# A change to a kernel

A Trainium2 kernel in raw Bass. Each change is traced through the code before it is run; then its result is given, and at the end why.

## The inputs

From the reference program:

~~~python
D_MODEL = 1024
BATCH = 1
SEQ = 1024
DEPTH = 1
DEC_BATCH = 8
DEC_SEQ = 4
PAST_LEN = 4096
PAGE_SIZE = 128
N_HEADS = 16
HEAD_DIM = D_MODEL // N_HEADS
N_KV_HEADS = 4
GQA_GROUP = N_HEADS // N_KV_HEADS
WINDOW = 128
ATTN_BLOCK = WINDOW
ROPE_THETA = 10000.0
NEG_INF = -1e30
LRU_WIDTH = D_MODEL
LRU_BLOCKS = 16
LRU_BLOCK_W = LRU_WIDTH // LRU_BLOCKS
CONV_WIDTH = 4
LRU_C = 8.0
N_GROUPS = 4
EXPERTS_PER_GROUP = 8
N_EXPERTS = N_GROUPS * EXPERTS_PER_GROUP
TOP_K = 2
D_EXPERT = D_MODEL // 2
MOE_BLOCK = 128
NORM_EPS = 1e-6
Q_DIM = N_HEADS * HEAD_DIM
KV_DIM = N_KV_HEADS * HEAD_DIM
IN_DIM = Q_DIM + 2 * KV_DIM + 2 * LRU_WIDTH + 2 * D_MODEL
kernel_name = 'hybrid_swa_rglru_hmoe_decode_step'
~~~

The reference program's inputs, by name, type and shape:

~~~text
x_prompt: float32 [1, 1024, 1024]
x_sample: float32 [8, 4, 1024]
cache_k_win: float32 [1, 8, 128, 4, 64]
cache_v_win: float32 [1, 8, 128, 4, 64]
state_conv: float32 [1, 8, 3, 1024]
state_h: float32 [1, 8, 1024]
c_prompt: float32 [1, 1024]
c_sample: float32 [8, 1024]
w_ada: float32 [1, 1024, 6144]
b_ada: float32 [1, 6144]
g_pre_mix: float32 [1, 1024]
g_post_mix: float32 [1, 1024]
g_pre_ffn: float32 [1, 1024]
g_post_ffn: float32 [1, 1024]
w_in: float32 [1, 1024, 5632]
sinks: float32 [1, 16]
w_conv: float32 [1, 4, 1024]
b_conv: float32 [1, 1024]
w_lru_a: float32 [1, 16, 64, 64]
b_lru_a: float32 [1, 1024]
w_lru_x: float32 [1, 16, 64, 64]
b_lru_x: float32 [1, 1024]
lru_lambda: float32 [1, 1024]
w_attn_branch: float32 [1, 1024, 1024]
w_lru_branch: float32 [1, 1024, 1024]
w_out: float32 [1, 1024, 1024]
w_router_group: float32 [1, 1024, 4]
b_router_group: float32 [1, 4]
w_router_expert: float32 [1, 1024, 32]
b_router_expert: float32 [1, 32]
w_exp_gate: float32 [1, 32, 1024, 512]
w_exp_up: float32 [1, 32, 1024, 512]
w_exp_down: float32 [1, 32, 512, 1024]
~~~

## The kernel

This version passes the check below. Parts that the changes do not touch are left out, as marked.

~~~python
from contextlib import ExitStack
from functools import lru_cache
import numpy as np
import concourse.bass as bass
from concourse import mybir
from concourse.alu_op_type import AluOpType as ALU
F32 = mybir.dt.float32
F32R = mybir.dt.float32r
BF16 = mybir.dt.bfloat16
I32 = mybir.dt.int32
U32 = mybir.dt.uint32
ACT = mybir.ActivationFunctionType
AX_X = mybir.AxisListType.X
P = 128
D = 1024
# ... lines 16 to 37 left out
PLANE = 2048
SPARE = (2 * PLANE, 2 * PLANE + 32)
# ... lines 40 to 56 left out
RAW, UP = 5, 3
# ... lines 58 to 75 left out
ROUNDS = len(QUARTERS) // LANES
assert CAPS[TAIL] == LANES and len(QUARTERS) == ROUNDS * LANES
MAXOV = worst_overflow()
MAXB = ROUNDS + 1 + MAXOV
OVJ = (TOK + P - 1) // P
LATE = ROUNDS % 2
# ... lines 82 to 89 left out
def expert_loads():
    when = {"gate": lambda n: (LAST[n] - 1, 1), "up": lambda n: (LAST[n], 0), "down": lambda n: (LAST[n], 2)}
    first = [(n, kind) for n in range(SETS) for kind in ("gate", "up", "down")]
    later = [(when[kind](n - SETS), n, kind) for n in range(SETS, TAIL) for kind in ("gate", "up", "down")]
    return first + [(n, kind) for _, n, kind in sorted(later, key=lambda t: t[:2])]
# ... lines 95 to 118 left out
class Chain:
# ... lines 120 to 128 left out
    def leave(self, trips):
        assert self.n == self.per, (self.n, self.per)
        self.base, self.n = self.start, self.kept + trips * self.per
def build(nc, I, O):
    ctx = ExitStack()
    with ctx:
# ... lines 135 to 253 left out
        h2T = at("h2T", [P, KC, P], 2 * big + (RAW - 1 + UP) * KC * P)
        h2Tb = at("h2Tb", [P, KC, P], 2 * big)
# ... lines 256 to 275 left out
        slot_from = keep("slot_from", [P, MAXB + 2], I32)
        slot_to = keep("slot_to", [P, MAXB], I32)
# ... lines 278 to 287 left out
        wsl = keep("wsl", [P, MAXB + 1])
        wcur = keep("wcur", [P, 1])
        tpid = keep("tpid", [P, 2, TILES * 2], BF16)
        most = keep("most", [P, MAXB], BF16)
# ... lines 292 to 298 left out
        xT2 = [at(f"xT2_{s}", [P, KC, P], e0 + (4 + s) * D) for s in range(2)]
# ... lines 300 to 349 left out
        ohblk = rtm("ohblk", [P, TK, MAXB], BF16)
        rhs2 = rtm("rhs2", [P, TK, 2, MAXB], BF16)
        slf = rtm("slf", [P, MAXB])
        cmpb = rtm("cmpb", [P, MAXOV, NE])
        rhs3 = rtm("rhs3", [P, TK, 3, MAXB], BF16)
# ... lines 355 to 359 left out
        ps = ctx.enter_context(nc.psum_tensor("ps", [P, 8, 512], F32))
# ... lines 361 to 404 left out
        lg_done, lg_kept = sem("lg_done"), sem("lg_kept")
        rt_ready, rt_pe, rt_exp, tables = sem("rt_ready"), sem("rt_pe"), sem("rt_exp"), sem("tables")
        srt_ready, srt_pe = sem("srt_ready"), sem("srt_pe")
        ld_g, ld_u, ld_d = [[sem(f"ld_{n}{s}") for s in range(SETS)] for n in "gud"]
        idx_ready, xg_ready, xg_used = sem("idx_ready"), [sem("xg_ready0"), sem("xg_ready1")], sem("xg_used")
        x_low_half, x_high_half = sem("x_low_half"), sem("x_high_half")
# ... lines 411 to 457 left out
        def _(sp):
# ... lines 459 to 478 left out
            def h_store(k):
                for dram, part in zip(hp_dram, (hp_up, hp_low)):
                    sp.dma_start(dram[:, k, :], part[:, k, :].bitcast(F32)).then_inc(st_h, 16)
# ... lines 482 to 535 left out
            def load_weights(key):
                n = STEP[key]
                kind, g, o = key
# ... lines 539 to 541 left out
                if kind == "out":
# ... lines 543 to 546 left out
                else:
                    sp.dma_start(wraw[n % RAW][:, :, :], I[f"w_{kind}"][o]).then_inc(ld_w[n % RAW], 16)
# ... lines 549 to 601 left out
            for g in range(GRP):
                for o in range(KC):
# ... lines 604 to 633 left out
                    if g == 0:
# ... lines 635 to 639 left out
                        if o == 3:
# ... lines 641 to 645 left out
                            sp.dma_start(most[:, :], I["most"]).then_inc(ld_route, 16)
# ... lines 647 to 657 left out
                h2_store(t, j, n)
            sp.wait_ge(st_x1, 16 * TILES)
            sp.wait_ge(st_h2, 16 * TILES)
            spread_rows(1, 2, G2p, 0)
            sp.wait_ge(h2_turned, 2 * TILES)
            for b in range(NB):
                sp.dma_start(G2s[NT * b:NT * (b + 1), :].rearrange("p (h n) -> p h n", h=2),
                             mod_dram[1, 2:4, 1 + b:2 + b, :].rearrange("h r n -> r h n").broadcast_to([NT, 2, 512])).then_inc(ld_spread, 16)
            def weights(kind, e):
                name, dims = {"gate": ("w_gate", "a (p k) n -> p (a k) n"), "up": ("w_up", "a (p k) n -> p (a k) n"),
                              "down": ("w_down", "a (p k) n -> p (a k) n")}[kind]
                return I[name][bass.ds(e, 1)].rearrange(dims, k=FC if kind == "down" else KC)
            buffers = {"gate": (wg, ld_g, gate_done), "up": (wu, ld_u, up_done), "down": (wd, ld_d, y_done)}
            sp.wait_ge(tables, 1)
            for n, kind in expert_loads():
                w, ld, done = buffers[kind]
                r = PLACE_RANK[n]
# ... lines 675 to 680 stand in the diff
            trips = sp.value_load(cnt_i[0:1, 0:1], min_val=1, max_val=MAXOV + 1)
            with sp.Fori(0, trips) as j:
                e = sp.value_load(blk_i[0:1, bass.ds(j, 1)], min_val=0, max_val=NE - 1)
                for kind in ("gate", "up", "down"):
                    w, ld, done = buffers[kind]
                    sp.wait_ge(done, j + ROUNDS)
                    sp.dma_start(w[TAIL % SETS][:, :, :], weights(kind, e)).then_inc(ld[TAIL % SETS], 16)
            sp.wait_ge(y_done, LAST[TAIL - 1] + 1)
            sp.sem_inc(idx_seen, 1)
# ... lines 690 to 695 stand in the diff
            for t in range(TILES):
                n = P if t < BLKS else NS
                sp.wait_ge(ld_rows[t % LF], 16 * (t // LF) + 16)
                sp.dma_start(fy[0:n, t, :, :], y_dram[0:2 * PLANE, :].rearrange("(k r) n -> r k n", k=2)[t * P:t * P + n, :, :]
                             ).then_inc(ld_rows[t % LF], 16)
            for t in range(TILES):
                n = P if t < BLKS else NS
                sp.wait_ge(y_added, t + 1)
                sp.dma_start(O["y"][t * P:t * P + n, :], fy[0:n, t, 1, :]).then_inc(st_out, 16)
            sp.wait_ge(st_out, 16 * TILES + 16)
            sp.wait_ge(st_side, 16 * 4)
            sp.wait_ge(st_kws, 32)
        @block.gpsimd
        def _(pool):
            pool.memset(ones[:, :], 1.0).then_inc(ones_set, 1)
            pool.memset(eps[:, :], EPS).then_inc(ones_set, 1)
            pool.memset(cE[:, :, :], 0.0).then_inc(ones_set, 1)
# ... lines 713 to 741 left out
            pool.wait_ge(tables, 2)
            pool.wait_ge(st_h2, 16 * TILES)
            def gather(n):
                s = n % 2
                pool.indirect_dma_start(xg[:, s, :], None, h2_dram[:, :], bass.IndirectOffsetOnAxis(slot_from[:, n:n + 1], 0),
                                        bounds_check=TOK - 1, oob_is_err=False).then_inc(xg_ready[s], 16)
            def scatter(n):
                s = n % 2
                pool.wait_ge(y_kept, n + 1)
                pool.indirect_dma_start(y_dram[:, :], bass.IndirectOffsetOnAxis(slot_to[:, n:n + 1], 0), ysb[:, s, :], None,
# ... lines 752 to 754 left out
            pool.wait_ge(xg_used, 1)
            gather(2)
            pool.wait_ge(tables, 4)
            for n in range(ROUNDS):
                if n + 3 <= ROUNDS:
                    pool.wait_ge(xg_used, n + 2)
# ... lines 761 to 763 left out
            trips = pool.value_load(cnt_i[0:1, 0:1], min_val=1, max_val=MAXOV + 1)
            with pool.Fori(0, trips) as j:
                pool.wait_ge(xg_used, j + ROUNDS + 1)
                pool.tensor_copy(idx[:, 0:1], slot_from[:, bass.ds(j + ROUNDS + 1, 1)]).then_inc(idx_ready, 1)
                pool.wait_ge(idx_ready, 2 * j + 1)
                pool.sem_inc(idx_seen, 1)
                pool.indirect_dma_start(xg[:, LATE, :], None, h2_dram[:, :], bass.IndirectOffsetOnAxis(idx[:, 0:1], 0),
                                        bounds_check=TOK - 1, oob_is_err=False).then_inc(xg_ready[LATE], 16)
                pool.wait_ge(y_kept, j + ROUNDS + 1)
                pool.tensor_copy(idx[:, 2:3], slot_to[:, bass.ds(j + ROUNDS, 1)]).then_inc(idx_ready, 1)
                pool.wait_ge(idx_ready, 2 * j + 2)
                pool.sem_inc(idx_seen, 1)
                pool.indirect_dma_start(y_dram[:, :], bass.IndirectOffsetOnAxis(idx[:, 2:3], 0), ysb[:, LATE, :], None,
                                        bounds_check=SPARE[1], oob_is_err=False).then_inc(st_y[LATE], 16)
                pool.tensor_copy(wcur[:, :], wsl[:, bass.ds(j + ROUNDS + 1, 1)]).then_inc(w_ready, 1)
            pool.wait_ge(xg_ready[LATE], 16 * trips + 16 * (ROUNDS // 2 + 1))
            pool.sem_inc(idx_seen, 1)
        @block.scalar
        def _(act):
# ... lines 783 to 797 left out
            def keep_ada(m):
                act.wait_ge(ada_done, m + 1)
                act.activation(modq[:, 1, :], ps[:, 4, :], ACT.Copy).then_inc(ada_kept, 1)
            def round_pair(b, n):
                ld, raw, up = ((ld_wA, wA, wA_up[n >= 7]), (ld_wB, wB, wB_up[(n > 1) + (n >= 6)]))[b]
                act.wait_ge(ld, 16 * n)
                act.activation(up[:, :, :], raw[:, :, :], ACT.Copy).then_inc(p_rounded, 1)
# ... lines 805 to 807 left out
            act.activation(rms_bc[:, :].rearrange("p (q t) -> p q t", q=4), ps[:, 0:4, 0:RQ], ACT.Copy).then_inc(setup_act, 1)
            round_pair(1, 1)
            for m in range(PIECES):
                act.wait_ge(hs_stage, 3 * m + 1)
                two = slice(2 * m, 2 * m + 2)
                act.activation(hp_up[:, two, SEQ:TOK], hT[:, two, SEQ:TOK], ACT.Copy).then_inc(hs_stage, 1)
# ... lines 814 to 821 left out
            act.activation(wV_up[:, :, :], wV[:, :, :], ACT.Copy).then_inc(p_rounded, 1)
# ... lines 823 to 828 left out
            def keep(n, dst, bank):
                act.wait_ge(proj_done, n + 1)
                act.activation(dst, ps[:, bank, 0:GW], ACT.Copy).then_inc(proj_kept, 1)
            def swap(n, src):
                act.wait_ge(proj_kept, 3 * n + 3)
                ge(act, rope_done, n)
                for q in range(4):
                    to, of = slice(32 * q, 32 * q + 32), slice(32 * (q ^ 1), 32 * (q ^ 1) + 32)
                    ins = act.activation(turned[to, :], src[of], ACT.Copy)
                ins.then_inc(swapped, 1)
            def keep_v(t):
                n = P if t < BLKS else NS
                act.wait_ge(v_done, t + 1)
                act.activation(vtok[0:n, t + 1, :], ps[0:n, 6 + t % 2, 0:KV], ACT.Copy).then_inc(v_kept, 1)
# ... lines 843 to 874 left out
            for hf in range(2):
                act.wait_ge(s_pe, 2 * hf + 2)
                act.activation(pTs[:, 4 * hf:4 * hf + 4, :], ps[:, (7, 4)[hf], :].rearrange("p (b r) -> p b r", b=4), ACT.Copy).then_inc(s_act, 1)
                act.wait_ge(s_pe, 2 * hf + 3)
                act.activation(pTn[:, 4 * hf:4 * hf + 4, :], ps[0:NS, s_bank(hf), :].rearrange("p (b r) -> p b r", b=4), ACT.Copy).then_inc(s_act, 1)
# ... lines 880 to 885 left out
            def keep_outs(i, s, done):
# ... lines 887 to 892 left out
                for o in done:
# ... lines 894 to 896 left out
                    if o < 3 and g < 2:
                        act.activation(xlp[:, XPAD + g * GW:XPAD + (g + 1) * GW], src, ACT.Copy).then_inc(proj_kept, 1)
                    elif o < 3:
                        act.activation(xlp[:, XPAD + g * GW:], ps[:, o % 3, 0:GW - NS], ACT.Copy)
                        act.activation(xls[:, :, XPAD:], ps[:, o % 3, GW - NS:GW].rearrange("p (b t) -> p b t", b=NB), ACT.Copy).then_inc(proj_kept, 1)
                    elif o < 6:
                        act.activation(yl[:, GC[g]], src, ACT.Copy).then_inc(proj_kept, 1)
# ... lines 904 to 921 left out
            def act_round(i, first=False):
                for s in range(KC + 2):
# ... lines 924 to 940 left out
                    if first and s < KC:
                        act.wait_ge(ada_done, PIECES + N_SLAB + 2 * s + 2)
                        act.activation(modq[:, 1, SB * s:SB * (s + 1)], ps[:, slab_bank(s), 0:SB], ACT.Copy).then_inc(ada_kept, 1)
                    if s < KC and not first:
                        keep_outs(i, s, [o for o, part in halves_at(s) if part])
# ... lines 946 to 950 left out
                    if 1 <= s <= KC and s % 2 == 0:
                        act.wait_ge(u_turned, 8 * i + s - 1 + 3)
                        act.wait_ge(u_pv, 8 * i + s - 1 + 1)
                        act.activation(pT[:, 1, :, :], ps[:, 6, :].rearrange("p (k q) -> p k q", k=4), ACT.Copy).then_inc(u_kept_a, 1)
                    if s >= 2:
                        act.wait_ge(u_pv, 8 * i + s - 2 + 3)
                        act.activation(oT[:, s - 2, bass.ds(i * P, P)], ps[:, 7, 0:P], ACT.Copy).then_inc(u_out, 1)
                    if s >= KC:
                        keep_outs(i, s, [o for o, part in halves_at(s) if part])
                        if not first:
                            lru_step(i, s)
            def round_source(q, g, raw, up):
# ... lines 963 to 965 left out
                for k in range(0, KC, 2):
                    act.activation(up[:, k:k + 2, 0:width(g)], raw[:, k:k + 2, 0:width(g)], ACT.Copy).then_inc(src_rounded, 1)
            def round_weights(n):
                if n < len(STEPS):
# ... lines 970 to 973 left out
                    act.activation(wup[n % UP][:, :, :], wraw[n % RAW][:, :, :], ACT.Copy).then_inc(w_rounded, 1)
# ... lines 975 to 987 left out
            def round_merged(g, o):
                follow(("lr", g, o))
                act.wait_ge(m_added, KC * g + o + 1)
                act.activation(m_up[g % 2][:, o, 0:width(g)], merged[g % 2][:, o, 0:width(g)], ACT.Copy).then_inc(m_rounded, 1)
# ... lines 992 to 1010 left out
            def keep_turned(g, j, part, at, turned=h2T, free=0):
                t, n = 3 * g + j, tiles(g)[j][2]
                act.wait_ge(h2_turned, 2 * t + part + 1)
                ge(act, lg_done, t - free)
                act.activation(turned[:, 4 * part:4 * part + 4, 0:n], ps[:, at, :].rearrange("p (k c) -> p k c", c=P)[:, :, 0:n],
                               ACT.Copy).then_inc(h2T_ready, 1)
            def turn_along(g, o, q):
                j, part = turning(g, o, q)
                if part in (0, 1):
                    keep_turned(g - 1, j, part, 7)
# ... lines 1021 to 1031 left out
            for g in range(GRP):
                act.wait_ge(proj_done, N_PROJ - 2 + g)
                act.activation(yl[:, GC[g]], ps[:, g, 0:GW], ACT.Copy).then_inc(proj_kept, 1)
# ... lines 1035 to 1070 left out
            for q in range(KC - 1):
                mix_piece(last, q)
            act.wait_ge(mix_sum, last + 1)
            for t, j, n in tiles(last):
                act.wait_ge(step_done, STEP["out", last, KC - 1] + 1 + j)
                act.activation(junk[0:n, 0:512], ps[0:n, mix_bank(last, 1, j), :], ACT.Square,
                               accum_out=tst[0:n, 1, j:j + 1]).then_inc(mix_sq, 1)
                act.wait_ge(mix_sq, 6 * last + 4 + j)
                act.activation(tst[0:n, 3, j:j + 1], tst[0:n, 1, j:j + 1], ACT.Sqrt, bias=tst[0:n, 2, j:j + 1],
                               scale=1.0 / D).then_inc(mix_root, 1)
            for t, j, n in tiles(last):
                act.wait_ge(x1_ready, t + 1)
                act.activation(junk[0:n, :], x1[j][0:n, :], ACT.Square, accum_out=tst[0:n, 4, j:j + 1]).then_inc(x1_sq, 1)
                act.wait_ge(x1_sq, t + 1)
                act.activation(tst[0:n, 5, j:j + 1], tst[0:n, 4, j:j + 1], ACT.Sqrt, bias=eps[0:n, :], scale=1.0 / D).then_inc(x1_root, 1)
                if j == 1:
                    for part in range(2):
# ... lines 1088 to 1094 stand in the diff
            act.activation(gex[:, :, :], gex[:, :, :], ACT.Exp)
            act.activation(e1[:, :], e1[:, :], ACT.Exp).then_inc(rt_exp, 1)
            act.wait_ge(rt_ready, 4)
            act.wait_ge(rt_exp, 1)
            act.activation(rhs2[:, :, 1, :], ohblk[:, :, :], ACT.Copy, scale=row1[:, :]).then_inc(rt_exp, 1)
            act.wait_ge(tables, 3)
            def keep_x(n):
                act.wait_ge(xg_used, n + 1)
                act.activation(xT2[n % 2][:, 0:4, :], ps[:, 0, :].rearrange("p (k c) -> p k c", c=P), ACT.Copy).then_inc(x_low_half, 1)
            def gate_sigmoid(n):
                act.wait_ge(gate_done, n + 1)
                if n:
                    act.wait_ge(a_ready, n)
                act.activation(sgm[:, :], ps[:, 2, :], ACT.Sigmoid).then_inc(sg_ready, 1)
            keep_x(0)
# ... lines 1110 to 1117 stand in the diff
                    gate_sigmoid(n + 1)
                act.wait_ge(y_half, n + 1)
                if n >= 2:
                    act.wait_ge(st_y[n % 2], 16 * (n // 2))
                act.activation(ysb[:, n % 2, 0:512], ps[:, 4, :], ACT.Copy, scale=wsl[:, n:n + 1])
                act.wait_ge(y_done, n + 1)
                act.activation(ysb[:, n % 2, 512:1024], ps[:, 5, :], ACT.Copy, scale=wsl[:, n:n + 1]
# ... lines 1125 to 1132 stand in the diff
                act.wait_ge(a_turned, j + ROUNDS + 1)
                act.activation(aT[:, :, :], ps[:, 6, :].rearrange("p (m c) -> p m c", c=P), ACT.Copy).then_inc(a_kept, 1)
                act.wait_ge(y_half, j + ROUNDS + 1)
                act.wait_ge(st_y[LATE], 16 * j + 16 * (ROUNDS // 2))
                act.wait_ge(w_ready, j + 1)
# ... lines 1138 to 1143 stand in the diff
                if t in BY_PE:
                    act.wait_ge(f_pe, BY_PE.index(t) + 1)
                else:
                    act.wait_ge(f_sum, BY_DVE.index(t) + 1)
                act.activation(fjunk[0:n, :], row_sum(t), ACT.Square, accum_out=fst[0:n, t, 0:1]).then_inc(ch_fin, 1)
                act.wait_ge(ch_fin, t + 1)
                act.activation(fst[0:n, t, 1:2], fst[0:n, t, 0:1], ACT.Sqrt, bias=eps[0:n, :], scale=1.0 / D).then_inc(f_sq, 1)
        @block.vector
        def _(dve):
            c = Chain(dve, ch_dve)
            V = nc.vector
            dve.wait_ge(setup_act, 1)
            dve.wait_ge(ones_set, 3)
            V.tensor_tensor(cE[:, :, 0:1 + NB], cS[:, :, :], cT[:, :, :], ALU.mult).then_inc(setup_dve, 1)
            dve.wait_ge(setup_act, 2)
            V.reciprocal(rq[:, :], rq[:, :]).then_inc(setup_dve, 1)
            dve.wait_ge(ld_first, 32)
# ... lines 1161 to 1434 left out
            def keep_logits(g, j, at):
                t, j, n = tiles(g)[j]
                dve.wait_ge(lg_done, t + 1)
                V.tensor_tensor(lg[0:n, t, :], ps[0:n, at[0], at[1]:at[1] + NG + NE], brt[0:n, :], ALU.add).then_inc(lg_kept, 1)
            def logits_along(g, o, q):
                j, part = turning(g, o, q)
                if part == 2:
                    keep_logits(g - 1, j, (7, 0))
# ... lines 1443 to 1502 left out
            def choose(t0, t1):
                ts, n = slice(t0, t1), t1 - t0
                k(V.tensor_copy(eix[:, ts, :], ei8[:, ts, 0:2]))
                k(V.scalar_tensor_tensor(eix[:, ts, :], bc(gix[:, ts].unsqueeze(2), (P, n, 2)), float(EPG), eix[:, ts, :], ALU.mult, ALU.add))
# ... lines 1507 to 1512 left out
            dve.wait_ge(lg_kept, 3 * last)
# ... lines 1514 to 1534 left out
            def last_h2(j):
                t, j, n = tiles(last)[j]
                dve.wait_ge(x1_root, last + j + 1)
                k(V.reciprocal(tst[0:n, 5, j:j + 1], tst[0:n, 5, j:j + 1]))
                dve.wait_ge(x1_ready, t + 1)
                k(V.scalar_tensor_tensor(xh[j][0:n, :], x1[j][0:n, :], tst[0:n, 5, j:j + 1], A2(t)[0:n, :], ALU.mult, ALU.mult))
                V.tensor_tensor(xh[j][0:n, :], xh[j][0:n, :], B2(t)[0:n, :], ALU.add).then_inc(h2_ready, 1)
            last_half(0)
            last_x1(0)
            last_half(1)
            last_x1(1)
            last_h2(0)
            last_half(2)
            last_x1(2)
            last_h2(1)
            last_h2(2)
            keep_logits(last, 0, (6, 0))
# ... lines 1552 to 1558 stand in the diff
            choose(3 * last, TILES)
            k(V.tensor_tensor(gex[:, :, :], lg[:, :, 0:NG], bc(gm8[:, :, 0:1], (P, TILES, NG)), ALU.subtract))
            V.tensor_tensor(e1[:, :], em8[:, :, 1], em8[:, :, 0], ALU.subtract).then_inc(rt_ready, 1)
            dve.wait_ge(rt_pe, 1)
            k(V.tensor_copy(cntf[:, :], ps[:, 7, TILES * NE:(TILES + 1) * NE]))
            k(V.scalar_tensor_tensor(key[:, :], cntf[:, :], float(NE), iot[:, 0:NE], ALU.mult, ALU.subtract))
            k(V.tensor_tensor(kdiag[:, :], key[:, :], ident[:, 0:NE], ALU.mult))
            k(V.tensor_reduce(kcol[:, :], kdiag[:, :], AX_X, ALU.add))
            V.tensor_scalar(lower[:, :], key[:, :], kcol[:, 0:1], None, ALU.is_lt).then_inc(srt_ready, 1)
            order, ends, sizes = ps[:, 5, 0:NE], ps[:, 5, NE:2 * NE], ps[:, 5, 2 * NE:3 * NE]
            dve.wait_ge(srt_pe, 1)
            V.tensor_scalar(ohrank[:, :], order, row0[:, 0:1], None, ALU.is_equal).then_inc(srt_ready, 1)
            dve.wait_ge(srt_ready, 2)
            k(V.tensor_tensor(eprod[:, :], ohrank[:, :], iot[:, 0:NE], ALU.mult))
            k(V.tensor_reduce(kcol[:, :], eprod[:, :], AX_X, ALU.add))
            V.tensor_copy(eid[:, :], kcol[:, :]).then_inc(tables, 1)
            dve.wait_ge(srt_pe, 2)
            k(V.tensor_tensor(over[:, :], cntf[:, :], sizes, ALU.subtract))
            k(V.tensor_copy(endf[:, :], ends))
            k(V.scalar_tensor_tensor(cmp9[:, :, :], bc(iot[:, 0:OVJ].unsqueeze(1), (P, NE, OVJ)), float(P),
# ... lines 1579 to 1581 left out
            k(V.tensor_tensor_scan(incl[:, :], bas[:, :], nbk[:, :], 0.0, ALU.mult, ALU.add))
            k(V.tensor_tensor(bas[:, :], incl[:, :], nbk[:, :], ALU.subtract))
            k(V.tensor_scalar(bas[:, :], bas[:, :], float(ROUNDS + 1), float(P), ALU.add, ALU.mult))
            k(V.tensor_tensor(bas[:, :], bas[:, :], endf[:, :], ALU.subtract))
            rank = ps[:, 7, 0:TILES * NE].rearrange("p (t e) -> p t e", t=TILES)
            k(V.tensor_tensor(qrk[:, :, :], rank, bc(endf[:, :].unsqueeze(1), (P, TILES, NE)), ALU.is_ge))
            k(V.tensor_tensor(qrk[:, :, :], qrk[:, :, :], bc(bas[:, :].unsqueeze(1), (P, TILES, NE)), ALU.mult))
            k(V.tensor_tensor(qrk[:, :, :], qrk[:, :, :], rank, ALU.add))
            for a in range(2):
                k(V.tensor_tensor(mq[:, :, a, :], oh[:, :, a, :], qrk[:, :, :], ALU.mult))
            k(V.tensor_reduce(pos_f[:, :], mq[:, :, :, :].rearrange("p t k e -> p (t k) e"), AX_X, ALU.add))
            k(V.tensor_copy(pos_i[:, :], pos_f[:, :]))
            k(V.tensor_scalar(sl_i[:, 0, :], pos_i[:, :], P - 1, None, ALU.bitwise_and))
            k(V.tensor_scalar(sl_i[:, 1, :], pos_i[:, :], 7, None, ALU.logical_shift_right))
            k(V.tensor_copy(sl_f[:, :, :], sl_i[:, :, :]))
            k(V.tensor_tensor(ohslot[:, :, :], bc(iot[:, :].unsqueeze(1), (P, TK, P)), bc(sl_f[:, 0, :].unsqueeze(2), (P, TK, P)), ALU.is_equal))
            V.tensor_tensor(ohblk[:, :, :], bc(iot[:, 0:MAXB].unsqueeze(1), (P, TK, MAXB)), bc(sl_f[:, 1, :].unsqueeze(2), (P, TK, MAXB)), ALU.is_equal).then_inc(rt_ready, 1)
# ... lines 1599 to 1609 stand in the diff
            k(V.reciprocal(wts[:, :, 0], gsm[:, :]))
            k(V.tensor_tensor(wts[:, :, 1], wts[:, :, 0], e1[:, :], ALU.mult))
            whole = wts[:, :, :].rearrange("p t k -> p (t k)")
            k(V.tensor_copy(wpart[0][:, :], whole))
            k(V.tensor_tensor(wrest[0][:, :], whole, wpart[0][:, :], ALU.subtract))
# ... lines 1615 to 1620 stand in the diff
            k(V.tensor_tensor(cmpb[:, :, :], bc(iot[:, 0:MAXOV].unsqueeze(2), (P, MAXOV, NE)),
                              bc(incl[:, :].unsqueeze(1), (P, MAXOV, NE)), ALU.is_ge))
            k(V.tensor_reduce(slf[:, 0:MAXOV], cmpb[:, :, :], AX_X, ALU.add))
            k(V.tensor_scalar(blk_i[:, 1:MAXOV + 1], slf[:, 0:MAXOV], float(NE - 1), None, ALU.min))
            k(V.scalar_tensor_tensor(eprod[:, :], order, float(PLACE_RANK[TAIL]), iot[:, 0:NE], ALU.is_equal, ALU.mult))
            k(V.tensor_reduce(kcol[:, :], eprod[:, :], AX_X, ALU.add))
            k(V.tensor_copy(blk_i[:, 0:1], kcol[:, :]))
            V.tensor_scalar(cnt_i[:, 0:1], incl[:, NE - 1:NE], 1.0, None, ALU.add).then_inc(tables, 1)
            def keep_x(n):
                dve.wait_ge(xg_used, n + 1)
                V.tensor_copy(xT2[n % 2][:, 4:8, :], ps[:, 1, :].rearrange("p (k c) -> p k c", c=P)).then_inc(x_high_half, 1)
            def gate_product(n):
                dve.wait_ge(sg_ready, n + 1)
                V.tensor_tensor(sgm[:, :], sgm[:, :], ps[:, 2, :], ALU.mult).then_inc(ch_moe, 1)
            keep_x(0)
            dve.wait_ge(rt_pe, 3)
            k(V.memset(wsl[:, MAXB:MAXB + 1], 0.0))
            k(V.tensor_copy(wsl[:, 0:MAXB], ps[:, 7, 0:MAXB]))
            for a in (1, 2):
                ins = k(V.tensor_tensor(wsl[:, 0:MAXB], wsl[:, 0:MAXB], ps[:, 7, a * MAXB:(a + 1) * MAXB], ALU.add))
# ... lines 1641 to 1648 stand in the diff
                if n + 1 < ROUNDS:
# ... lines 1650 to 1662 stand in the diff
                V.tensor_tensor(fy[0:n, t, 0, :], fy[0:n, t, 0, :], fy[0:n, t, 1, :], ALU.add).then_inc(f_sum, 1)
            dve.wait_ge(ld_spread, 16 * (4 + NB))
            add_second(0)
            for t in range(TILES):
                n, G2 = (P, G2p) if t < BLKS else (NS, G2s)
                if t + 1 in BY_DVE:
                    add_second(t + 1)
                dve.wait_ge(f_sq, t + 1)
                V.reciprocal(fst[0:n, t, 1:2], fst[0:n, t, 1:2]).then_inc(ch_fin2, 1)
                dve.wait_ge(ch_fin2, 2 * t + 1)
                if t in BY_PE:
                    pe_bank = 2 * BY_PE.index(t) % 8
                    V.scalar_tensor_tensor(fy[0:n, t, 0, :].rearrange("p (h n) -> p h n", h=2), ps[0:n, pe_bank:pe_bank + 2, :], fst[0:n, t, 1:2],
                                           G2[0:n, :].rearrange("p (h n) -> p h n", h=2), ALU.mult, ALU.mult).then_inc(ch_fin2, 1)
                else:
                    V.scalar_tensor_tensor(fy[0:n, t, 0, :], fy[0:n, t, 0, :], fst[0:n, t, 1:2], G2[0:n, :],
                                           ALU.mult, ALU.mult).then_inc(ch_fin2, 1)
# ... lines 1680 to 1684 left out
        def _(pe):
# ... lines 1686 to 1779 left out
            def outs(i, s):
                for o, part in halves_at(s):
                    out = ps[:, o % 3, 0:GW]
                    if part == 0 or o >= 6:
                        pe.wait_ge(proj_kept, number(i, o) - 2)
                    if (o, part) == (0, 0):
                        pe.wait_ge(p_split, PAIR[0, i + 6])
                    if (o, part) == (3, 0):
# ... lines 1788 to 1791 left out
                    if o < 6:
                        up, low = (wA_up[i >= 1], wA_low) if o < 3 else (wB_up[2], wB_low)
                        ins = project(out, up, low, o % 3, range(4 * part, 4 * part + 4))
                        if part:
# ... lines 1796 to 1905 left out
            def product(kind, g, o):
                key, w = (kind, g, o), width(g)
                n, q, out = STEP[key], SOURCES[kind], ps[:, bank(key), 0:w]
# ... lines 1909 to 1919 left out
                for k in range(KC):
                    if o == 0 and kind == "ga" and k % 4 == 0:
# ... lines 1922 to 1952 left out
            def turn(g, j, part, at):
                t, j, n = tiles(g)[j]
                pe.wait_ge(h2_ready, t + 1)
                for k in range(4):
                    ins = pe.transpose(ps[:, at, k * P:k * P + n], xh[j][0:n, (4 * part + k) * P:(4 * part + k + 1) * P], ident[0:n, 0:n])
                ins.then_inc(h2_turned, 1)
            def logits(g, j, at, turned=h2T):
                t, j, n = tiles(g)[j]
                pe.wait_ge(h2T_ready, 2 * t + 2)
                chunk_sum(ps[0:n, at[0], at[1]:at[1] + NG + NE], lambda k: turned[:, k, 0:n], lambda k: wr[:, k, :]).then_inc(lg_done, 1)
            def turn_along(g, o, q):
                j, part = turning(g, o, q)
                if part == 0:
                    ge(pe, lg_kept, 3 * (g - 1) + j)
                    turn(g - 1, j, 0, 7)
                if part == 1:
                    pe.wait_ge(h2T_ready, 2 * (3 * (g - 1) + j) + 1)
                    turn(g - 1, j, 1, 7)
                if part == 2:
                    pe.wait_ge(ld_route, 112)
                    logits(g - 1, j, (7, 0))
# ... lines 1974 to 1994 left out
                    out = ps[:, 7, t * NE:(t + 1) * NE]
                    for b in range(min(t + 1, TILES)):
                        w = ubf[0:rows(b), 0 if b == t else 1, :]
                        ins = mm(out, w, ohs[0:rows(b), b, :], t == 0 and b == 0, b == min(t, TILES - 1))
                return ins
            def keep_warm(count):
                for _ in range(count):
                    mm(ps[:, 3, 0:2 * P], ubf[:, 0, :], ubf[:, :, :].rearrange("p a b -> p (a b)"), True, True)
            for q in range(KC):
                mix(last, q)
            pe.wait_ge(rt_ready, 1)
            rank(0, 3 * last)
            keep_warm(44)
            pe.wait_ge(lg_kept, 3 * last)
            for j in range(3):
                pe.wait_ge(mix_kept, 6 * last + 3 + j)
                pe.wait_ge(mix_sq, 6 * last + 3 + j)
# ... lines 2012 to 2022 stand in the diff
            keep_warm(8)
            pe.wait_ge(srt_ready, 1)
            mm(ps[:, 5, 0:NE], ubf[0:NE, 1, :], lower[0:NE, :], True, True).then_inc(srt_pe, 1)
            pe.wait_ge(srt_ready, 2)
            mm(ps[:, 5, NE:2 * NE], capt[0:NE, 0, :], ohrank[0:NE, :], True, True)
            mm(ps[:, 5, 2 * NE:3 * NE], capt[0:NE, 1, :], ohrank[0:NE, :], True, True)
            for t in range(TILES):
                ins = mm(ps[:, 7, t * NE:(t + 1) * NE], capt[0:NE, 2, :], ohrank[0:NE, :], False, True)
            ins.then_inc(srt_pe, 1)
            keep_warm(50)
            pe.wait_ge(rt_ready, 5)
            pe.wait_ge(rt_exp, 3)
            for q in range(TK):
# ... lines 2036 to 2042 stand in the diff
                                       xg[:, s, :].rearrange("r (p k) -> r k p", k=KC)[:, k, :], ident[:, :])
                return ins
            def turn_rows(n):
                pe.wait_ge(xg_ready[n % 2], 16 * (n // 2) + 16)
                if n:
                    pe.wait_ge(x_low_half, n)
                    pe.wait_ge(x_high_half, n)
                turn_x(n % 2).then_inc(xg_used, 1)
            def rows_times(bank, ks, groups, s, w):
                for k in ks:
                    for row, count, b in groups:
                        ins = mm(ps[row:row + count, bank, :], xT2[s][:, k, row:row + count], w[b][:, k, :], k == 0, k == KC - 1)
                return ins
            def loaded(ld, r):
                for row, count, n in lanes(r):
                    if FIRST[n] == r:
                        pe.wait_ge(ld[n % SETS], 16 * (n // SETS) + 16)
            def groups_of(r):
                return [(row, count, n % SETS) for row, count, n in lanes(r)]
            def down(groups, done):
                for nn in range(2):
                    cols = slice(nn * 512, (nn + 1) * 512)
                    for m in range(FC):
                        for row, count, b in groups:
                            ins = mm(ps[row:row + count, 4 + nn, :], aT[:, m, row:row + count], wd[b][:, m, cols], m == 0, m == FC - 1)
                    ins.then_inc(done[nn], 1)
            def turn_act():
                for m in range(FC):
                    ins = pe.transpose(ps[:, 6, m * P:(m + 1) * P], act_h[:, :].rearrange("r (p m) -> r m p", m=FC)[:, m, :], ident[:, :])
                return ins
            def gate(n, h):
                if h == 0:
                    pe.wait_ge(x_low_half, n + 1)
                    if n:
                        pe.wait_ge(ch_moe, n)
                    loaded(ld_g, n)
# ... lines 2079 to 2095 stand in the diff
                rows_times(3, range(KC), groups_of(n), n % 2, wu).then_inc(up_done, 1)
                if n + 1 < ROUNDS:
                    gate(n + 1, 0)
                pe.wait_ge(a_ready, n + 1)
                turn_act().then_inc(a_turned, 1)
                if n + 1 < ROUNDS:
                    gate(n + 1, 1).then_inc(gate_done, 1)
                pe.wait_ge(a_kept, n + 1)
                if n:
                    pe.wait_ge(y_kept, n)
                loaded(ld_d, n)
                down(groups_of(n), (y_half, y_done))
            trips = pe.value_load(cnt_i[0:1, 0:1], min_val=1, max_val=MAXOV + 1)
# ... lines 2109 to 2116 stand in the diff
                pe.wait_ge(ld_g[TAIL % SETS], 16 * j + 16 * (before + 1))
                rows_times(2, range(KC), whole, LATE, wg).then_inc(gate_done, 1)
                pe.wait_ge(ld_u[TAIL % SETS], 16 * j + 16 * (before + 1))
                rows_times(3, range(KC), whole, LATE, wu).then_inc(up_done, 1)
                pe.wait_ge(a_ready, j + ROUNDS + 1)
                turn_act().then_inc(a_turned, 1)
                pe.wait_ge(a_kept, j + ROUNDS + 1)
# ... lines 2124 to 2132 stand in the diff
                    pe.wait_ge(ch_fin2, 2 * BY_PE[i - 4] + 2)
                for h in range(2):
                    for a in range(2):
                        ins = mm(ps[:, (2 * i + h) % 8, :], ident[:, :], fy[:, t, a, 512 * h:512 * h + 512], a == 0, a == 1)
                ins.then_inc(f_pe, 1)
HEADS = [8 * (c // 4) + 4 * a + c % 4 for c in range(KC) for a in range(2)]
def layouts(g):
    x = np.concatenate([g["x_prompt"][0], g["x_sample"].reshape(NS, D)])
    chunks = lambda w: np.ascontiguousarray(w.reshape(KC, P, w.shape[1] // P, P).transpose(2, 1, 0, 3))
    by_part = lambda v: v.reshape(KC, P, *v.shape[1:]).swapaxes(0, 1)
    w_in = g["w_in"][0]
    q, k, v, xl, yl, ga, gr = np.split(w_in, np.cumsum([D, KV, KV, D, D, D]), axis=1)
    q = q.reshape(D, 16, HD)[:, HEADS].reshape(D, D)
    w_at = g["w_attn_branch"][0].reshape(16, HD, D)[HEADS].reshape(D, D)
    lg = np.zeros((KC, P, 2, P), np.float32)
    for m, name in enumerate(("w_lru_a", "w_lru_x")):
        w = g[name][0].reshape(KC, 2, HD, HD)
# ... lines 2150 to 2175 left out
def constants():
# ... lines 2177 to 2195 left out
    tpid[:, 0] = np.arange(TILES * 2) // 2 + np.arange(TILES * 2) % 2 * (PLANE // P) - 4 * PLANE // P
    tpid[:, 1] = q + 1
    most = np.full((P, MAXB), 8.0 * PLANE, np.float32)
    most[0] = np.resize(SPARE, MAXB)
# ... lines 2200 to 2203 left out
    return {
# ... lines 2205 to 2207 left out
        "iota": np.tile(m.astype(np.float32), (P, 1)), "upper": upper.astype(bf16), "tpid": tpid.astype(bf16), "most": most.astype(bf16), "capt": capt.astype(bf16),
# ... lines 2209 to 2217 left out
def kernel(x_prompt, x_sample, cache_k_win, cache_v_win, state_conv, state_h, c_prompt, c_sample,
# ... lines 2219 to 2230 left out
    I = {n: nc.dram_tensor(n, list(v.shape), mybir.dt.from_np(v.dtype), kind="ExternalInput").ap() for n, v in arrays.items()}
    O = {n: nc.dram_tensor(n, list(s), F32, kind="ExternalOutput").ap() for n, s in shapes.items()}
# ... lines 2233 to 2236 left out
~~~

## The check

Each version is built for the chip and then run in the instruction-level simulator with its race detector on. The run must end, and the outputs must be finite and agree with the reference within bounds. A version can fail by a data race, a semaphore race, a deadlock, NaN or inf, wrong values, a read of memory that it has not written, or a refusal by the build. The simulator fills memory that was never written with NaN and refuses most reads of bytes that still belong to an earlier tile.

## Change 1, to the kernel above

~~~diff
--- before.py
+++ after.py
@@ -675,6 +675,8 @@
                 e = sp.value_load(eid[r:r + 1, 0:1], min_val=0, max_val=NE - 1)
                 if n >= SETS:
                     sp.wait_ge(done, LAST[n - SETS] + 1)
+                if (n, kind) == (0, "down"):
+                    sp.wait_ge(xg_ready[0], 16)
                 if (n, kind) == (SETS - 1, "down"):
                     sp.wait_ge(tables, 4)
                 sp.dma_start(w[n % SETS][:, :, :], weights(kind, e)).then_inc(ld[n % SETS], 16)
@@ -690,6 +692,8 @@
             sp.wait_ge(st_x1, 16 * TILES)
             sp.dma_start(x1f[:, 0:BLKS, :], x1_dram[0:SEQ, :].rearrange("(t p) n -> p t n", p=P)).then_inc(ld_x1, 16)
             sp.dma_start(x1f[0:NS, BLKS, :], x1_dram[SEQ:TOK, :]).then_inc(ld_x1, 16)
+            sp.wait_ge(x_low_half, trips + ROUNDS + 1)
+            sp.wait_ge(x_high_half, trips + ROUNDS + 1)
             sp.wait_ge(st_y[1 - LATE], 16 * ((ROUNDS + 1) // 2))
             sp.wait_ge(st_y[LATE], 16 * trips + 16 * (ROUNDS // 2))
             sp.sem_inc(idx_seen, 1)
@@ -1088,7 +1092,7 @@
                         keep_turned(last, 0, part, (4, 5)[part])
             for j in (1, 2):
                 for part in range(2):
-                    keep_turned(last, j, part, ((0, 3), (4, 5))[j - 1][part], (h2Tb, h2T)[j - 1], 1)
+                    keep_turned(last, j, part, ((0, 2), (4, 5))[j - 1][part], (h2Tb, h2T)[j - 1], 1)
             act.wait_ge(ld_route, 112)
             act.activation(row1[:, :], tpid[:, 1, 0:1], ACT.Copy).then_inc(rt_exp, 1)
             act.wait_ge(rt_ready, 3)
@@ -1110,8 +1114,7 @@
             gate_sigmoid(0)
             act.wait_ge(tables, 4)
             for n in range(ROUNDS):
-                if n + 1 < ROUNDS:
-                    keep_x(n + 1)
+                keep_x(n + 1)
                 act.wait_ge(a_turned, n + 1)
                 act.activation(aT[:, :, :], ps[:, 6, :].rearrange("p (m c) -> p m c", c=P), ACT.Copy).then_inc(a_kept, 1)
                 if n + 1 < ROUNDS:
@@ -1125,8 +1128,6 @@
                                ).then_inc(y_kept, 1)
             trips = act.value_load(cnt_i[0:1, 0:1], min_val=1, max_val=MAXOV + 1)
             with act.Fori(0, trips) as j:
-                act.wait_ge(xg_used, j + ROUNDS + 1)
-                act.activation(xT2[LATE][:, 0:4, :], ps[:, 0, :].rearrange("p (k c) -> p k c", c=P), ACT.Copy).then_inc(x_low_half, 1)
                 act.wait_ge(gate_done, j + ROUNDS + 1)
                 act.wait_ge(a_ready, j + ROUNDS)
                 act.activation(sgm[:, :], ps[:, 2, :], ACT.Sigmoid).then_inc(sg_ready, 1)
@@ -1138,6 +1139,8 @@
                 act.activation(ysb[:, LATE, 0:512], ps[:, 4, :], ACT.Copy, scale=wcur[:, 0:1])
                 act.wait_ge(y_done, j + ROUNDS + 1)
                 act.activation(ysb[:, LATE, 512:1024], ps[:, 5, :], ACT.Copy, scale=wcur[:, 0:1]).then_inc(y_kept, 1)
+                act.wait_ge(xg_used, j + ROUNDS + 2)
+                act.activation(xT2[LATE][:, 0:4, :], ps[:, 0, :].rearrange("p (k c) -> p k c", c=P), ACT.Copy).then_inc(x_low_half, 1)
             act.activation(fst[:, 0, 1:2], eps[:, :], ACT.Sqrt)
             for t in range(TILES):
                 n = P if t < BLKS else NS
@@ -1552,7 +1555,7 @@
             dve.wait_ge(lg_kept, 3 * last + 1)
             best(3 * last, 3 * last + 1)
             for j in (1, 2):
-                keep_logits(last, j, ((1, 2)[j - 1], 0))
+                keep_logits(last, j, ((1, 6)[j - 1], 64 * (j - 1)))
             dve.wait_ge(lg_kept, TILES)
             dve.wait_ge(h2_ready, TILES)
             best(3 * last + 1, TILES)
@@ -1599,11 +1602,6 @@
             dve.wait_ge(rt_ready, 4)
             V.tensor_tensor(rhs2[:, :, 0, :], ohblk[:, :, :], bc(tpid[:, 0, :].unsqueeze(2), (P, TK, MAXB)), ALU.mult).then_inc(rt_ready, 1)
             k(V.memset(slot_from[:, :], PLANE - 1))
-            dve.wait_ge(rt_pe, 2)
-            k(V.tensor_scalar(slf[:, :], ps[:, 6, MAXB:2 * MAXB], float(4 * PLANE - 1), None, ALU.add))
-            k(V.scalar_tensor_tensor(slf[:, :], ps[:, 6, 0:MAXB], float(P), slf[:, :], ALU.mult, ALU.add))
-            k(V.tensor_tensor(slot_to[:, :], slf[:, :], most[:, :], ALU.min))
-            V.tensor_scalar(slot_from[:, 0:MAXB], slot_to[:, :], PLANE - 1, None, ALU.bitwise_and).then_inc(tables, 1)
             dve.wait_ge(rt_exp, 2)
             k(V.tensor_reduce(gsm[:, :], gex[:, :, :], AX_X, ALU.add))
             k(V.scalar_tensor_tensor(gsm[:, :], e1[:, :], 1.0, gsm[:, :], ALU.add, ALU.mult))
@@ -1615,6 +1613,11 @@
             k(V.tensor_copy(wpart[1][:, :], wrest[0][:, :]))
             k(V.tensor_tensor(wrest[1][:, :], wrest[0][:, :], wpart[1][:, :], ALU.subtract))
             k(V.tensor_copy(wpart[2][:, :], wrest[1][:, :]))
+            dve.wait_ge(rt_pe, 2)
+            k(V.tensor_scalar(slf[:, :], ps[:, 6, MAXB:2 * MAXB], float(4 * PLANE - 1), None, ALU.add))
+            k(V.scalar_tensor_tensor(slf[:, :], ps[:, 6, 0:MAXB], float(P), slf[:, :], ALU.mult, ALU.add))
+            k(V.tensor_tensor(slot_to[:, :], slf[:, :], most[:, :], ALU.min))
+            V.tensor_scalar(slot_from[:, 0:MAXB], slot_to[:, :], PLANE - 1, None, ALU.bitwise_and).then_inc(tables, 1)
             for a in range(3):
                 ins = V.tensor_tensor(rhs3[:, :, a, :], ohblk[:, :, :], bc(wpart[a][:, :].unsqueeze(2), (P, TK, MAXB)), ALU.mult)
             ins.then_inc(rt_ready, 1)
@@ -1641,8 +1644,7 @@
             dve.sem_inc(tables, 1)
             gate_product(0)
             for n in range(ROUNDS):
-                if n + 1 < ROUNDS:
-                    keep_x(n + 1)
+                keep_x(n + 1)
                 dve.wait_ge(ch_moe, n + 1)
                 dve.wait_ge(up_done, n + 1)
                 V.tensor_tensor(act_h[:, :], sgm[:, :], ps[:, 3, :], ALU.mult).then_inc(a_ready, 1)
@@ -1650,13 +1652,13 @@
                     gate_product(n + 1)
             trips = dve.value_load(cnt_i[0:1, 0:1], min_val=1, max_val=MAXOV + 1)
             with dve.Fori(0, trips) as j:
-                dve.wait_ge(xg_used, j + ROUNDS + 1)
-                V.tensor_copy(xT2[LATE][:, 4:8, :], ps[:, 1, :].rearrange("p (k c) -> p k c", c=P)).then_inc(x_high_half, 1)
                 dve.wait_ge(sg_ready, j + ROUNDS + 1)
                 V.tensor_tensor(sgm[:, :], sgm[:, :], ps[:, 2, :], ALU.mult).then_inc(ch_moe, 1)
                 dve.wait_ge(ch_moe, j + ROUNDS + 1)
                 dve.wait_ge(up_done, j + ROUNDS + 1)
                 V.tensor_tensor(act_h[:, :], sgm[:, :], ps[:, 3, :], ALU.mult).then_inc(a_ready, 1)
+                dve.wait_ge(xg_used, j + ROUNDS + 2)
+                V.tensor_copy(xT2[LATE][:, 4:8, :], ps[:, 1, :].rearrange("p (k c) -> p k c", c=P)).then_inc(x_high_half, 1)
             def add_second(t):
                 n = P if t < BLKS else NS
                 dve.wait_ge(ld_rows[t % LF], 16 * (t // LF + 2))
@@ -2012,11 +2014,16 @@
                 if j == 2:
                     pe.wait_ge(h2T_ready, 2 * 3 * last + 2)
                 turn(last, j, 0, (4, 0, 4)[j])
-                turn(last, j, 1, (5, 3, 5)[j])
+                turn(last, j, 1, (5, 2, 5)[j])
+                keep_warm(5)
                 if j:
                     pe.wait_ge(mix_kept, 6 * last + 4 + j)
                     pe.wait_ge(mix_sq, 6 * last + 4 + j)
-                logits(last, j, ((6, 1, 2)[j], 0), (h2T, h2Tb, h2T)[j])
+                if j == 2:
+                    pe.wait_ge(lg_kept, 3 * last + 1)
+                logits(last, j, ((6, 1, 6)[j], 64 * (j // 2)), (h2T, h2Tb, h2T)[j])
+                if j < 2:
+                    keep_warm(6)
             keep_warm(20)
             pe.wait_ge(rt_ready, 2)
             rank(3 * last, TILES + 1).then_inc(rt_pe, 1)
@@ -2036,7 +2043,7 @@
                 n = rows(q // 2)
                 ins = mm(ps[:, 6, 0:2 * MAXB], ohslot[0:n, q, :], rhs2[0:n, q, :, :].rearrange("p a b -> p (a b)"), q == 0, q == TK - 1)
             ins.then_inc(rt_pe, 1)
-            keep_warm(30)
+            keep_warm(24)
             def turn_x(s):
                 for k in range(KC):
                     ins = pe.transpose(ps[:, k // 4, (k % 4) * P:(k % 4 + 1) * P],
@@ -2079,17 +2086,16 @@
                 else:
                     pe.wait_ge(x_high_half, n + 1)
                 return rows_times(2, range(4 * h, 4 * h + 4), groups_of(n), n % 2, wg)
-            turn_rows(0)
             pe.wait_ge(rt_ready, 6)
             for q in range(TK):
                 n = rows(q // 2)
                 ins = mm(ps[:, 7, 0:3 * MAXB], ohslot[0:n, q, :], rhs3[0:n, q, :, :].rearrange("p a b -> p (a b)"), q == 0, q == TK - 1)
             ins.then_inc(rt_pe, 1)
+            turn_rows(0)
             gate(0, 0)
             gate(0, 1).then_inc(gate_done, 1)
             for n in range(ROUNDS):
-                if n + 1 < ROUNDS:
-                    turn_rows(n + 1)
+                turn_rows(n + 1)
                 if n:
                     pe.wait_ge(a_ready, n)
                 loaded(ld_u, n)
@@ -2109,8 +2115,6 @@
             whole = [(0, P, TAIL % SETS)]
             before = len([n for n in range(TAIL) if n % SETS == TAIL % SETS])
             with pe.Fori(0, trips) as j:
-                pe.wait_ge(xg_ready[LATE], 16 * j + 16 * (ROUNDS // 2 + 1))
-                turn_x(LATE).then_inc(xg_used, 1)
                 pe.wait_ge(x_low_half, j + ROUNDS + 1)
                 pe.wait_ge(x_high_half, j + ROUNDS + 1)
                 pe.wait_ge(ch_moe, j + ROUNDS)
@@ -2124,9 +2128,13 @@
                 pe.wait_ge(y_kept, j + ROUNDS)
                 pe.wait_ge(ld_d[TAIL % SETS], 16 * j + 16 * (before + 1))
                 down(whole, (y_half, y_done))
+                pe.wait_ge(xg_ready[LATE], 16 * j + 16 * (ROUNDS // 2 + 2))
+                turn_x(LATE).then_inc(xg_used, 1)
             for i, t in enumerate(BY_PE):
                 pe.wait_ge(ld_rows[t % LF], 16 * (t // LF + 2))
                 if i == 0:
+                    pe.wait_ge(x_low_half, trips + ROUNDS + 1)
+                    pe.wait_ge(x_high_half, trips + ROUNDS + 1)
                     pe.wait_ge(st_y[1 - LATE], 16 * ((ROUNDS + 1) // 2))
                     pe.wait_ge(st_y[LATE], 16 * trips + 16 * (ROUNDS // 2))
                 if i >= 4:
~~~

### Trace

1. The hunks, in order.
   - SP: wait on `xg_ready[0]` before the (0, "down") load.
   - SP: waits on `x_low_half`/`x_high_half` at trips+ROUNDS+1 before the `fy` loads.
   - ACT: tile 1's second transpose is kept from bank 2, not 3.
   - ACT: `keep_x(n + 1)` is unconditional; the loop's copy into `xT2[LATE]` moves to the end with `xg_used` j+ROUNDS+2.
   - DVE: the last tile's logits are read at bank 6, column 64.
   - DVE: the `slot_to`/`slot_from` block moves below the `wpart` splits.
   - DVE: the same `keep_x` rotation as ACT.
   - PE: banks (5,2,5); new `keep_warm` calls (bank 3); tile 2's logits go to bank 6 after an `lg_kept` wait.
   - PE: `keep_warm(24)`; `turn_rows(0)` goes after the `rhs3` product; `turn_rows(n + 1)` is unconditional.
   - PE: the loop's turn moves after `down`; new waits precede the final sums.

2. Bank 2 for tile 1's part 1. Bank 2 used to be written only at j=2, after `mix_kept` 6*last+6, while j=1's turn waits only 6*last+4. That pattern suggests `mix_bank(last, 1, j)` = j, so bank 2 may hold tile 2's unread mix result. Can the transpose overwrite it? `turn` also has `pe.wait_ge(h2_ready, t + 1)`. DVE order is `last_half(2)`, `last_x1(2)`, `last_h2(1)`, so that increment follows DVE's read for tile 2. On ACT, the loop with `mix_sq` runs through j=2, with its own wait at 6*last+6, before the `x1_sq` loop. `last_h2(1)` waits on a `x1_root` from that later loop. Both readers therefore precede `h2_ready` for tile 1. The body of `last_half` is left out, but the Trainium skill's PSUM page states that the ScalarE and VectorE queues are strict FIFO.

3. Does ACT read the right banks? PE writes (4,5), (0,2), (4,5); ACT keeps (4,5), (0,2), (4,5). j=2's reuse of 4 and 5 still waits `h2T_ready` 6*last+2. They agree.

4. `keep_warm(5)` and `keep_warm(6)` write bank 3. `keep_warm(44)` already wrote it before this loop with fewer waits, and tile 1's transpose no longer sits there. No reader of bank 3 remains in this phase.

5. Bank 6 shared by tile 0 (column 0) and tile 2 (column 64). Does the second group's `first_mm` disturb the first? Only has_written bits are cleared, and `pe.wait_ge(lg_kept, 3 * last + 1)` makes DVE's read of tile 0 finish first. DVE issues `keep_logits(last, 0, ...)` after `last_h2(2)`, needing only tile 0's `lg_done`, so no cycle forms. DVE reads `at = (6, 64)`; the PE slice is 64 to 64+NG+NE = 100. The block-table product overwrites bank 6 only after `rt_ready` 5, which DVE raises after all logits are kept.

6. The moved slot block. It reads bank 6 after `rt_pe` 2, which needs `rt_ready` 5 and `rt_exp` 3. The DVE lines now ahead of it need `rt_exp` 2, raised by ACT after `rt_ready` 3. ACT's third `rt_exp` needs `rt_ready` 4. No edge points back. `slf` is reused only later, by the `cmpb` reduction; the `slot_from` memset is still ahead of the slot write. The `tables` order 1,2,3,4 holds.

7. `turn_rows(0)` after the `rhs3` product. PE waits `rt_ready` 6, raised before DVE reaches `keep_x(0)`. DVE then waits `xg_used` 1, while PE raises `rt_pe` 3 and goes on to the turn. Gather 0 needs `tables` 2 and `st_h2`, neither depending on the turn. Bank 7's rank readers on DVE finish before `rt_ready` 6.

8. SP's new `xg_ready[0]` wait. Could gather 2 help meet 16? Gather 2 follows `xg_used` 1, which PE raises only after seeing 16 from gather 0. SP waited for all `st_h2` stores earlier, so gather 0 does not depend on SP's pending loads.

9. Static rounds. At n=ROUNDS-1, `turn_rows(ROUNDS)` waits `xg_ready[LATE]` at 16*(ROUNDS//2)+16. Slots 0..ROUNDS of that parity number ROUNDS//2+1 for either parity, so the count is exact. The pool condition `n + 3 <= ROUNDS` issues gather ROUNDS once `xg_used` is ROUNDS-1, though the issuing line is left out. The waits `x_low_half`, `x_high_half` ≥ ROUNDS free banks 0 and 1. `keep_x(ROUNDS)` writes `xT2[LATE]`, last read in round ROUNDS-2, which precedes that turn on PE.

10. The dynamic loop. j=0: PE waits x halves ROUNDS+1, met by `keep_x(ROUNDS)`. Pool waits `xg_used` ROUNDS+1 and gathers column ROUNDS+1, taking `xg_ready[LATE]` to 16*(ROUNDS//2+2). PE waits that value after `down`, turns, and raises `xg_used` to ROUNDS+2; ACT and DVE copy then. A middle j shifts everything by j. At j=trips-1 the column is trips+ROUNDS, at most MAXB; `slot_from` has MAXB+2 columns, memset to PLANE-1. Out-of-range rows leave `xg` with earlier bytes, so the surplus turn reads written data and its result is unused.

11. Overwrites in that loop. `xT2[LATE]` is rewritten only after the turn's increment, which follows trip j's gate and up products; matmuls complete in order by the TensorE page. Banks 0 and 1 are rewritten after trip j's opening waits for both halves. `idx[:, 0:1]` is rewritten after `xg_used` j+ROUNDS+1, hence after the previous gather landed. Can ACT and PE block each other? ACT finishes `y_kept` and then waits the turn; the turn needs `down` and pool's gather, which precedes pool's `y_kept` wait. No.

12. The tail. The surplus keep reads banks 0 and 1 and writes `xT2[LATE]` after the last output. PE's first final sum writes banks 0 and 1 behind both new waits: initial ROUNDS+1 plus trips increments is exactly trips+ROUNDS+1. SP has the same waits before `fy`. `x1f` is loaded before them; could it overlap `xT2[LATE]`? SP reaches that load after `y_done` trips-1+ROUNDS, when the earlier version could still be writing `xT2[LATE]` for its last trip, so an overlap would already have raced there. The offsets are left out.

13. Weighing. No cycle, miscount or missing wait appears. The riskiest new access is the transpose into bank 2; `pe.wait_ge(h2_ready, t + 1)` together with the order of `last_half(2)` before `last_h2(1)` closes it. The next is the surplus turn at the tail, closed by the two new waits on PE and SP. A pass is forecast, with the unseen memory layout as the remaining doubt.

Verdict before the run: it passes the check (chance of passing: 85 in 100).

### Result

The version passed the check. It also gave the right result on a Trainium2 chip.

## Why change 1 passed

A near version failed with a data race:

~~~text
RaceCondition: Single-core race (core 0)
WRITE(fy_226) without proper synchronization with prior op WRITE(xT2_0_220) which is DVE instruction #1350, but this WRITE is only synchronized with DVE instructions through #1349. The current op is SDMA packets on HWDGE queue of SP (qSPDynamicHW) engines 0,1,2,3,4,5,6,7,8,9,10,11,12,13,14,15 (#398 on engine 0).
Prior Instruction I-7921 : DVE TensorCopy wait:S[xg_used]>=R[DVE_tmp_7918] out=[dt.float32@xT2_0_220_set+512:[[1024, 128], [1, 512]]] in=[dt.float32@ps_set+512:[[4096, 128], [1, 512]]]  update:S[x_high_half]++1
[cut]
~~~

From that version to this one:

~~~diff
--- before.py
+++ after.py
@@ -693,4 +693,6 @@
             sp.dma_start(x1f[:, 0:BLKS, :], x1_dram[0:SEQ, :].rearrange("(t p) n -> p t n", p=P)).then_inc(ld_x1, 16)
             sp.dma_start(x1f[0:NS, BLKS, :], x1_dram[SEQ:TOK, :]).then_inc(ld_x1, 16)
+            sp.wait_ge(x_low_half, trips + ROUNDS + 1)
+            sp.wait_ge(x_high_half, trips + ROUNDS + 1)
             sp.wait_ge(st_y[1 - LATE], 16 * ((ROUNDS + 1) // 2))
             sp.wait_ge(st_y[LATE], 16 * trips + 16 * (ROUNDS // 2))
@@ -2132,4 +2134,6 @@
                 pe.wait_ge(ld_rows[t % LF], 16 * (t // LF + 2))
                 if i == 0:
+                    pe.wait_ge(x_low_half, trips + ROUNDS + 1)
+                    pe.wait_ge(x_high_half, trips + ROUNDS + 1)
                     pe.wait_ge(st_y[1 - LATE], 16 * ((ROUNDS + 1) // 2))
                     pe.wait_ge(st_y[LATE], 16 * trips + 16 * (ROUNDS // 2))
~~~

The change moves the token copy to the end of each trip, so the last trip makes a surplus copy that nothing consumes. The near version's message says that the `fy` load overlaps `xT2_0`: the SP-queue write of `fy` was ordered with DVE only through #1349, while #1350, the trailing `V.tensor_copy(xT2[LATE][:, 4:8, :], ...)`, was not covered. Its register-valued `xg_used` wait and `x_high_half` update identify the loop copy.

SP's older wait, `st_y[LATE]` at `16 * trips + 16 * (ROUNDS // 2)`, proves the last scatter landed. That implies `y_kept` and the last `a_ready` product, but both come before the surplus copies. The copies formerly stood at the head of the trip, so that same chain covered them.

The added SP wait `x_high_half, trips + ROUNDS + 1` closes the named pair: `keep_x` gives ROUNDS+1 increments and the loop gives trips. The `x_low_half` wait does the same for ACT's half. The PE waits state the same order for the first final sum, which writes PSUM banks 0 and 1. PE's `ld_rows` wait ahead of them should already imply it, since the `fy` load it waits for now follows SP's waits; a version with SP's waits but without PE's is not shown. The rule comes from the code and the message: a wait covers only what precedes its increment.

The trace in hindsight. The forecast was right. Step 12 decided it: the initial ROUNDS+1 plus trips increments is exactly trips+ROUNDS+1, and SP and PE both wait for that. It did not say that `fy` overlaps `xT2_0`, which the message shows.

Step 2 rested on a guess at `mix_bank` and on the left-out body of `last_half`. Step 9 rested on the unseen line that issues the gather, and step 12's `x1f` argument on the earlier version's pass, since the offsets are left out. The pass bears out the conclusions drawn from these, though it does not show the left-out values themselves; the chip also gave the right result.

To carry over. When a loop's prefetch copy moves from the head to the tail of the trip, check that every later reuse of its destination and source banks is ordered after the copy of the surplus trip, as a wait on the copy's own semaphore at the count with the surplus trip does, directly or through another engine, since waits on the trip's output no longer cover it.
